# A change to a kernel

A Trainium2 kernel in Tile. Each change is traced through the code before it is run; then its result is given, and at the end why.

## The inputs

From the reference program:

~~~python
D_MODEL = 1024
BATCH = 1
SEQ = 512
DEPTH = 1
GRID_W = 64
CTX_LEN = 256
D_MIX = D_MODEL
RMS_EPS = 1e-6
A_WIDTH = D_MIX // 4
A_HEADS = 4
A_HD = A_WIDTH // A_HEADS
A_CONV = 4
LRU_C = 8.0
A_COLS = 2 * A_WIDTH
B_WIDTH = D_MIX // 4
B_HD = 64
B_HEADS = B_WIDTH // B_HD
DECAY_RANK = 64
ICLR_RANK = 64
GATE_RANK = 64
GN_EPS = 64e-5
B_COLS = 3 * B_WIDTH + DECAY_RANK + ICLR_RANK + GATE_RANK
B_SPLITS = (B_WIDTH, 2 * B_WIDTH, 3 * B_WIDTH, 3 * B_WIDTH + DECAY_RANK,
            3 * B_WIDTH + DECAY_RANK + ICLR_RANK)
C_WIDTH = D_MIX // 2
C_HD = 64
C_HEADS = C_WIDTH // C_HD
WIN_H = 8
WIN_W = 16
C_COLS = 3 * C_WIDTH
IN_COLS = A_COLS + B_COLS + C_COLS
N_EXPERTS = 32
TOP_K = 4
D_FF = D_MODEL
SWIGLU_ALPHA = 1.702
SWIGLU_LIMIT = 7.0
MOE_BLOCK = 128
kernel_name = 'hybrid_lru_rwkv7_natten_moe_dit'
~~~

The reference program's inputs, by name, type and shape:

~~~text
x: float32 [1, 512, 1024]
c: float32 [1, 1024]
ctx: float32 [1, 256, 1024]
c_ctx: float32 [1024]
ada_w: float32 [1, 1024, 6144]
ada_b: float32 [1, 6144]
norm_mix_g: float32 [1, 1024]
norm_ffn_g: float32 [1, 1024]
w_in: float32 [1, 1024, 3008]
w_out: float32 [1, 1024, 1024]
lru_conv_w: float32 [1, 2, 4, 256]
lru_conv_b: float32 [1, 2, 256]
lru_wr: float32 [1, 2, 4, 64, 64]
lru_br: float32 [1, 2, 256]
lru_wi: float32 [1, 2, 4, 64, 64]
lru_bi: float32 [1, 2, 256]
lru_lambda: float32 [1, 2, 256]
rwkv_mu: float32 [1, 2, 960]
rwkv_w0: float32 [1, 2, 256]
rwkv_w2: float32 [1, 2, 64, 256]
rwkv_a0: float32 [1, 2, 256]
rwkv_a2: float32 [1, 2, 64, 256]
rwkv_g2: float32 [1, 64, 256]
rwkv_kk: float32 [1, 256]
rwkv_ka: float32 [1, 256]
rwkv_rk: float32 [1, 4, 64]
rwkv_lnx_g: float32 [1, 256]
rwkv_lnx_b: float32 [1, 256]
na_rpb: float32 [1, 8, 15, 31]
router_w: float32 [1, 1024, 32]
router_b: float32 [1, 32]
moe_w_gu: float32 [1, 32, 1024, 2048]
moe_b_gu: float32 [1, 32, 2048]
moe_w_dn: float32 [1, 32, 1024, 1024]
moe_b_dn: float32 [1, 32, 1024]
final_g: float32 [1024]
~~~

## The kernel

This version passes the check below. Parts that the changes do not touch are left out, as marked.

~~~python
import contextlib
from contextlib import ExitStack
import numpy as np
import concourse.bass as bass
import concourse.tile as tile
from concourse import mybir
from concourse._compat import with_exitstack
from concourse.masks import make_identity
F32 = mybir.dt.float32
F32R = mybir.dt.float32r
BF16 = mybir.dt.bfloat16
I32 = mybir.dt.int32
# ... lines 13 to 18 left out
IOA = bass.IndirectOffsetOnAxis
D = 1024
N_TOK = 512
NCX = 256
NL = 512
T = NCX + NL
# ... lines 25 to 49 left out
class Mixer:
    def __init__(self, tc, I, ident):
        self.tc, self.I, self.ident, self.nc = tc, I, ident, tc.nc
    def pool(self, c, **k):
        return c.enter_context(self.tc.tile_pool(**k))
    def loads(self, ctx, right):
        nc, I, ident = self.nc, self.I, self.ident
        V, S_, P_, G_ = nc.vector, nc.scalar, nc.tensor, nc.gpsimd
# ... lines 58 to 60 left out
        xs = self.pool(p0, name="xs", bufs=1)
# ... lines 62 to 87 left out
        for n_, s_ in (('convb', 'lru_conv_b'), ('br', 'lru_br'), ('bi', 'lru_bi'), ('lam', 'lru_lambda'), ('w0', 'rwkv_w0'), ('a0', 'rwkv_a0')):
            prow(prb, n_, flat(I[s_][0]))
        for n_, s_ in (('kk', 'rwkv_kk'), ('ka', 'rwkv_ka'), ('lnxg', 'rwkv_lnx_g'), ('lnxb', 'rwkv_lnx_b')):
# ... lines 91 to 102 left out
        self.xs, self.pra, self.prb = xs, pra, prb
        self.mr = mp.tile([128, 3, 512], F32, name="mr")
        self.dp = self.pool(ctx, name="mdram", bufs=1, space=DRAM)
    def constants(self):
        nc, ident, mp, xs = self.nc, self.ident, self.mp, self.xs
        V, G_ = nc.vector, nc.gpsimd
# ... lines 109 to 148 left out
    def first_norm(self, ctx):
        nc, ident, mp, p0, x_sb, epsc = self.nc, self.ident, self.mp, self.p0, self.x_sb, self.epsc
        V, S_, P_, G_ = nc.vector, nc.scalar, nc.tensor, nc.gpsimd
        mm = P_.matmul
# ... lines 153 to 160 left out
        sg = mp.tile([128, 16], F32, name="csig")
# ... lines 162 to 207 left out
    def col(self, name, j=0):
# ... lines 209 to 213 left out
        self.sg = self.pool(self.ph, name="sg", bufs=2, side="right")
# ... lines 215 to 220 left out
        for c0, w in cols:
# ... lines 222 to 228 left out
        sl = slice(q * 128, (q + 1) * 128)
# ... lines 230 to 233 left out
        mm = self.nc.tensor.matmul
# ... lines 235 to 246 left out
    def projections(self, tasks):
# ... lines 248 to 253 left out
        def split(i):
# ... lines 255 to 264 left out
    def lru(self, pL, psL, xa, ga, yA):
        nc, mp = self.nc, self.mp
        V, S_, P_, G_ = nc.vector, nc.scalar, nc.tensor, nc.gpsimd
        mm = P_.matmul
        pb = self.pb
        lam = pb[:, PO['lam']:PO['lam'] + 4]
        sp8, e_, s_, s2, ac, nsp = (mp.tile([128, 4], F32, name=f"sp{i}") for i in range(6))
        S_.activation(e_, lam, AF.Abs)
        S_.activation(e_, e_, AF.Exp, scale=-1.0)
        V.tensor_scalar(s_, e_, 2.0, None, op0=ALU.add)
        V.reciprocal(s_, s_)
        V.tensor_tensor(s_, s_, e_, op=ALU.mult)
        V.tensor_tensor(s2, s_, s_, op=ALU.mult)
# ... lines 278 to 281 left out
        V.tensor_tensor(ac, ac, s_, op=ALU.mult)
        V.tensor_scalar(sp8, lam, -1.0, 0.0, op0=ALU.mult, op1=ALU.max)
        V.scalar_tensor_tensor(sp8, ac, 2.0, sp8, op0=ALU.mult, op1=ALU.add)
        V.tensor_scalar(sp8, sp8, 4.0, None, op0=ALU.mult)
        V.tensor_scalar(nsp, sp8, -1.0, None, op0=ALU.mult)
        yield
        for ct in range(2):
            qs = pL.tile([128, 2, T], F32, tag="qs", name="qs")
            aa, hx = [], []
            for d in range(2):
                dc = d * 2 + ct
                xc = pL.tile([128, T], F32, tag="xc", name="xc")
# ... lines 294 to 327 left out
            for d in range(2):
# ... lines 329 to 333 left out
                else:
                    V.tensor_tensor_scan(out=hsc[:, 0:NCX][:, ::-1], data0=y[:, 0:NCX][:, ::-1], data1=u[:, 0:NCX][:, ::-1], initial=0.0, op0=ALU.mult, op1=ALU.add)
                    V.tensor_tensor_scan(out=hsc[:, NCX:T][:, ::-1], data0=y[:, NCX:T][:, ::-1], data1=u[:, NCX:T][:, ::-1], initial=hsc[:, 0:1], op0=ALU.mult, op1=ALU.add)
# ... lines 337 to 343 stand in the diff
            S_.activation(z, z, AF.Tanh, scale=float(np.sqrt(2.0 / np.pi)))
            V.scalar_tensor_tensor(z, z, 1.0, g, op0=ALU.add, op1=ALU.mult)
            V.tensor_tensor(hs[0][:, NCX:T], hs[0][:, NCX:T], hs[1][:, NCX:T], op=ALU.add)
            V.scalar_tensor_tensor(yA[:, ct, :], z, 0.5, hs[0][:, NCX:T], op0=ALU.mult, op1=ALU.mult)
            yield
    def keys(self, tp, psE):
        nc, mp = self.nc, self.mp
        V, S_, P_, G_ = nc.vector, nc.scalar, nc.tensor, nc.gpsimd
        mm = P_.matmul
# ... lines 353 to 357 left out
            sq = tp.tile([128, T], F32, tag="st", name="sq")
# ... lines 359 to 366 left out
            nb = tp.tile([128, T], F32, tag="st", name="nb")
# ... lines 368 to 378 left out
        V.tensor_scalar(self.kah, ka, 0.5, None, op0=ALU.mult)
        V.tensor_scalar(self.ka1, ka, -0.5, 1.0, op0=ALU.mult, op1=ALU.add)
    def early(self, g, ep, psE, res):
        nc = self.nc
        V, S_, P_, G_ = nc.vector, nc.scalar, nc.tensor, nc.gpsimd
        mm = P_.matmul
# ... lines 385 to 388 left out
        P = ep.tile([64, 16, 16], F32, tag="P", name="P")
        for d in range(2):
# ... lines 391 to 401 left out
            sgm = ep.tile([128, 2, 128], F32, tag="sg", name="sg")
# ... lines 403 to 432 left out
            for hu in range(4):
                src = bass.AP(tensor=bad.tensor, offset=bad[d, 0:1, hu * 128:hu * 128 + 1].offset, ap=[[16 * 512 + 16, 8], [512, 16], [1, 16]])
# ... lines 435 to 472 left out
    def late(self, g, d, lp, psR, u, st):
        nc, ident = self.nc, self.ident
        V, S_, P_, G_ = nc.vector, nc.scalar, nc.tensor, nc.gpsimd
        mm = P_.matmul
# ... lines 477 to 484 left out
        X = t_("X", [128, 4, 128])
# ... lines 486 to 514 left out
        Y = t_("Y", [128, 4, 128])
# ... lines 516 to 526 left out
        V.tensor_tensor(X, hv(b), X, op=ALU.add)
# ... lines 528 to 531 left out
        V.tensor_tensor(XT, hv(b), XT, op=ALU.add)
# ... lines 533 to 536 left out
        Y = t_("Y", [128, 4, 128])
# ... lines 538 to 542 left out
        V.tensor_tensor(XT, hv(b), XT, op=ALU.add)
# ... lines 544 to 552 left out
        first = st['n'] == 0
# ... lines 554 to 612 left out
    def finish(self, fp, psR, yB):
        nc, ident = self.nc, self.ident
        V, S_, P_, G_ = nc.vector, nc.scalar, nc.tensor, nc.gpsimd
        mm = P_.matmul
# ... lines 617 to 620 left out
        V.tensor_scalar(sgl, sgl, 0.5, 0.5, op0=ALU.mult, op1=ALU.add)
        yt = fp.tile([128, 4, 2, 2, 64], F32, name="yt")
# ... lines 623 to 631 left out
        V.tensor_reduce(mean, yf, axis=AX.X, op=ALU.add)
        V.tensor_scalar(mean, mean, 1.0 / 64, None, op0=ALU.mult)
        V.tensor_tensor(yf, yf, mean.unsqueeze(2).to_broadcast([128, 16, 64]), op=ALU.subtract)
# ... lines 635 to 637 left out
        V.tensor_reduce(var, ysq, axis=AX.X, op=ALU.add)
        S_.activation(var, var, AF.Sqrt, scale=1.0 / 64, bias=self.epsc[:, 1:2])
        V.reciprocal(var, var)
        V.tensor_tensor(yf, yf, var.unsqueeze(2).to_broadcast([128, 16, 64]), op=ALU.mult)
# ... lines 642 to 674 left out
        V, G_ = nc.vector, nc.gpsimd
        cl = p.tile([128, 1], F32, name="cl")
        cli = p.tile([128, 1], I32, name="cli")
        G_.iota(cl, [[0, 1]], base=0, channel_multiplier=1, allow_small_or_imprecise_dtypes=True)
        V.tensor_copy(cli, cl)
        V.tensor_scalar(cli, cli, 15, None, op0=ALU.bitwise_and)
        V.tensor_copy(cl, cli)
        kc = p.tile([128, 32], F32, name="kc")
        G_.iota(kc, [[1, 32]], base=0, channel_multiplier=0, allow_small_or_imprecise_dtypes=True)
        st = p.tile([128, 1], F32, name="wst")
# ... lines 685 to 699 left out
    def attention(self, p, psA, yC):
        nc, ident = self.nc, self.ident
        V, S_, P_, G_ = nc.vector, nc.scalar, nc.tensor, nc.gpsimd
        mm = P_.matmul
# ... lines 704 to 729 left out
        W = {}
# ... lines 731 to 756 left out
        def turn(i):
            pe = W.pop(('pe', i))
            b = psA.tile([128, 512], F32, tag="t", name="t")
            for t in range(4):
                P_.transpose(b[:, t * 128:(t + 1) * 128], pe[:, t * 128:(t + 1) * 128], ident)
            pT = p.tile([128, 512], F32, tag="pT", name="pT")
            S_.copy(pT, b)
            W[('pT', i)] = pT
# ... lines 765 to 787 left out
    def heads(self, ctx, yA, yB, yC):
        nc, tc = self.nc, self.tc
        V, S_, P_, G_ = nc.vector, nc.scalar, nc.tensor, nc.gpsimd
# ... lines 791 to 800 left out
        sg = self.sg
# ... lines 802 to 804 left out
        pL = self.pool(sL, name="pL", bufs=1)
        psL = self.pool(sL, name="psL", bufs=2, space=PSUM)
        I = self.I
# ... lines 808 to 817 left out
            def f(bc, bl):
                S_.copy(xa[q][:, 0:NCX], bc[:, :NCX])
                S_.copy(xa[q][:, NCX:T], bl)
# ... lines 821 to 827 left out
        def shift(out, bnk, j, a, n, P=128):
# ... lines 829 to 832 left out
            def f(bc, bl):
                if ctxt:
                    shift(t, bc, j, 0, NCX, P)
                    shift(t, bl, j, NCX, NL, P)
                else:
                    shift(t, bl, j, 0, NL, P)
# ... lines 839 to 842 left out
            def f(bc, bl):
                t = sg.tile([128, T], F32, tag="st", name="st")
                o, i = grid(t[:, 0:NL], bl, 16)
                S_.activation(o, i, AF.Copy, scale=0.125)
                nc.sync.dma_start(self.qd[ct], t[:, 0:NL])
            return False, f
        def kv(bc, bl):
            t = sg.tile([128, T], F32, tag="st", name="st")
# ... lines 851 to 855 left out
            def f(bc, bl):
                nc.sync.dma_start(self.kd[ct], kv(bc, bl))
            return True, f
        def use_v(ct):
            def f(bc, bl):
                t = kv(bc, bl)
                vt = sg.tile([128, 9, 128], F32, tag="vt", name="vt", bufs=1)
                at = [0, 128] + [NCX + 128 * e for e in range(4)] + [NCX + 64 + 128 * e for e in range(3)]
                for i0, n in ((0, 4), (4, 4), (8, 1)):
                    b = self.psI.tile([128, 512], F32, tag="b", name="vT")
                    for i in range(n):
                        P_.transpose(b[:, i * 128:(i + 1) * 128], t[:, at[i0 + i]:at[i0 + i] + 128], self.ident)
                    V.tensor_copy(vt[:, i0:i0 + n, :], b[:, :n * 128].rearrange("p (i c) -> p i c", i=n))
                nc.sync.dma_start(self.vd[ct].rearrange("p (a c) -> p a c", a=9), vt)
# ... lines 870 to 883 left out
        for _ in range(4):
# ... lines 885 to 901 left out
        ep = self.pool(sE, name="ep", bufs=1)
# ... lines 903 to 912 left out
        for d in range(2):
            st = dict(n=0, S=[l1.tile([128, 2, 128], F32, name=f"S{d}{i}") for i in range(2)], G=[l1.tile([128, 2, 128], F32, name=f"G{d}{i}") for i in range(2)])
            for t in st['S'] + st['G']:
                G_.memset(t, 0.0)
            sts.append(st)
# ... lines 918 to 924 stand in the diff
        self.masks(pa1)
        sP = ctx.enter_context(ExitStack())
# ... lines 927 to 945 left out
    def modulations(self, p, ps):
        nc, I = self.nc, self.I
        V, G_ = nc.vector, nc.gpsimd
# ... lines 949 to 968 left out
    def output(self, right, yA, yB, yC, ex, ep):
        nc, I, ident = self.nc, self.I, self.ident
        V, S_, P_, G_ = nc.vector, nc.scalar, nc.tensor, nc.gpsimd
        mm = P_.matmul
        wo = []
        for c_ in range(2):
# ... lines 975 to 987 left out
        self.wl = {s: ex.load_w(s - NR) for s in SEQ_POS[:NS]}
        ych = [yA[:, 0], yA[:, 1], yB[:, 0], yB[:, 1]] + [yC[:, c_] for c_ in range(4)]
        st2 = op_.tile([128, 8], F32, name="st2")
        def route(i, h2):
# ... lines 992 to 997 left out
            ex.route_tile(i, h2T, ps.tile([128, 512], F32, tag="t", name="lg", bufs=2))
        last = None
        for i in range(4):
# ... lines 1001 to 1011 left out
            for hf in range(2):
                sl = slice(hf * 512, (hf + 1) * 512)
# ... lines 1014 to 1027 left out
        scr = [op_.tile([128, D], F32, tag="xr", name="scr", bufs=2) for _ in range(2)]
        p1 = op_.tile([128, D], F32, tag="xl", name="p1")
        ex.route(ep, lambda nm: ps.tile([128, 512], F32, tag="t", name=nm, bufs=2), [t[:, :NR * NR].rearrange("p (a b) -> p a b", a=NR) for t in scr] + [p1[:, :512].rearrange("p (a b) -> p a b", a=4)])
NE = 32
FF = 1024
NS = 1
# ... lines 1034 to 1044 stand in the diff
        self.w_gu, self.b_gu, self.w_dn, self.b_dn = (I[n][0] for n in ('moe_w_gu', 'moe_b_gu', 'moe_w_dn', 'moe_b_dn'))
    def constants(self, cp, zp, dp):
        nc = self.nc
        V, G_ = nc.vector, nc.gpsimd
        self.iota = cp.tile([128, 128], F32, name="iota")
        G_.iota(self.iota, [[1, 128]], base=0, channel_multiplier=0, allow_small_or_imprecise_dtypes=True)
        pf = cp.tile([128, 1], F32, name="pf")
# ... lines 1052 to 1057 stand in the diff
        V.memset(self.onesb, 1.0)
        self.ub = cp.tile([128, 128], BF16, name="ub")
        G_.affine_select(self.ub, self.onesb, pattern=[[1, 128]], compare_op=ALU.is_gt, fill=0.0, base=0, channel_multiplier=-1)
        self.q = q = cp.tile([128, 3], F32, name="q64")
        V.tensor_scalar(q[:, 0:1], pf, 64.0, None, op0=ALU.is_ge)
        V.tensor_scalar(q[:, 1:2], pf, 32.0, None, op0=ALU.is_ge)
# ... lines 1064 to 1069 stand in the diff
        s = 0
        while s < NE:
            e = s
            while e < NE and CAPS[e] == CAPS[s]:
                e += 1
            V.memset(self.caps[:, s:e], float(CAPS[s]))
# ... lines 1076 to 1081 stand in the diff
        V.tensor_copy(pd[:, :, :, 0], self.padtok.unsqueeze(2).to_broadcast([128, 5, NE]))
        nc.gpsimd.dma_start(self.tbl.rearrange("(j p) r c -> p j r c", p=128), pd)
        z = zp.tile([128, 256], F32, name="z")
        G_.memset(z, 0.0)
        for t in (self.acc, self.h2d):
            nc.gpsimd.dma_start(t[N_TOK:].rearrange("p (a b) -> p a b", a=4), z.unsqueeze(1).to_broadcast([128, 4, 256]))
        self.ordi = cp.tile([1, NE], I32, name="ordi")
# ... lines 1089 to 1097 stand in the diff
        wg = self.w_gu[e] if fixed else self.w_gu[bass.ds(e, 1)].rearrange("o d f -> (o d) f")
        wd = self.w_dn[e] if fixed else self.w_dn[bass.ds(e, 1)].rearrange("o d f -> (o d) f")
        tl = []
        for c_ in range(2):
            for off in (0, FF):
                t = self.ring().rearrange("p (k f) -> p k f", k=8)
                nc.sync.dma_start(t, wg[:, off + c_ * 512:off + (c_ + 1) * 512].rearrange("(k p) f -> p k f", p=128))
                tl.append(t)
        for c_ in range(2):
            t = self.ring().rearrange("p (q f) -> p q f", q=4)
# ... lines 1108 to 1123 stand in the diff
        self.rw = tp.tile([128, 8, NE], F32, name="rw")
        nc.scalar.dma_start(self.rw, self.I['router_w'][0].rearrange("(k p) e -> p k e", p=128))
        rb1 = tp.tile([1, NE], F32, name="rb1")
        nc.scalar.dma_start(rb1, self.I['router_b'][0:1])
# ... lines 1128 to 1137 left out
        V = nc.vector
# ... lines 1139 to 1147 left out
    def route(self, ep, bank, scr):
        nc, tc, tp = self.nc, self.tc, self.tp
        V, S_, P_, G_ = nc.vector, nc.scalar, nc.tensor, nc.gpsimd
# ... lines 1151 to 1159 left out
        ex = tp.tile([128, 4, 4], F32, name="ex")
# ... lines 1161 to 1169 left out
        V.tensor_tensor(pl1, pl1, mem, op=ALU.mult)
        V.tensor_scalar(pl1, pl1, -1.0, None, op0=ALU.add)
        P1 = scr[2]
        V.tensor_tensor(P1, iota.unsqueeze(1).to_broadcast([128, 4, 128]), pl1.unsqueeze(2).to_broadcast([128, 4, 128]), op=ALU.is_equal)
        V.tensor_reduce(sm, ex, axis=AX.X, op=ALU.add)
# ... lines 1175 to 1192 left out
        self.first = (fi, f1[:, 1:2])
# ... lines 1194 to 1196 left out
        V.scalar_tensor_tensor(key, cnt, float(NE), self.desc, op0=ALU.mult, op1=ALU.add)
        gt = scr[0]
        kk = key[:, NS:]
        V.tensor_tensor(gt, kk.unsqueeze(1).to_broadcast([128, NR, NR]), kk.unsqueeze(2).to_broadcast([128, NR, NR]), op=ALU.is_gt)
# ... lines 1201 to 1204 left out
        V.scalar_tensor_tensor(dv, ppv, float(NE), rank.unsqueeze(1).to_broadcast([128, 4, NE]), op0=ALU.mult, op1=ALU.add)
        dst = tp.tile([128, 16], F32, name="dst")
        dsti = self.dsti = ep.tile([128, 16], I32, name="dsti")
        for i in range(4):
# ... lines 1209 to 1214 stand in the diff
        V = nc.vector
        trow = self.trow = self.tbl.rearrange("s r c -> (s r) c")
        scat = []
        for i in range(4):
            for k in range(4):
                ins = nc.gpsimd.indirect_dma_start(out=trow, out_offset=IOA(ap=dsti[:, 4 * i + k:4 * i + k + 1], axis=0), in_=data[:, i, k, :], in_offset=None)
                for s in scat:
# ... lines 1222 to 1231 stand in the diff
        def idx(t, mul, col, name):
            o = ep.tile([128, NE], I32, name=name)
            if mul == 1:
                V.tensor_copy(o, t[:, :, 0])
            else:
                f = ep.tile([128, NE], F32, tag="idxf", name="idxf", bufs=2)
                V.scalar_tensor_tensor(f, t[:, :, 0], float(mul), self.q[:, col:col + 1].to_broadcast([128, NE]), op0=ALU.mult, op1=ALU.add)
                V.tensor_copy(o, f)
# ... lines 1240 to 1246 stand in the diff
                g = idx(t, 2, 0, nm)
# ... lines 1248 to 1253 stand in the diff
        V = nc.vector
        V.tensor_tensor(eq, rank[:, NS:].unsqueeze(1).to_broadcast([128, NR, NR]), self.iota[:, :NR].unsqueeze(2).to_broadcast([128, NR, NR]), op=ALU.is_equal)
        ordf = tp.tile([128, NE], F32, name="ordf")
        V.tensor_tensor(tmp, eq, self.iota[:, NS:NE].unsqueeze(1).to_broadcast([128, NR, NR]), op=ALU.mult)
# ... lines 1258 to 1263 stand in the diff
        V.tensor_copy(cnts[:, NR:], cnt[:, :NS])
        ovf = self.ovf
        ovi = tp.tile([1, NE], I32, name="ovi")
# ... lines 1267 to 1269 left out
        V.tensor_scalar(ovi, ovi, 6, None, op0=ALU.arith_shift_right)
        V.tensor_copy(ovf[:, 0], ovi)
        V.memset(ovf[:, 3], 1.0)
        V.tensor_tensor_scan(out=ovf[:, 1], data0=ovf[:, 3], data1=ovf[:, 0], initial=0.0, op0=ALU.mult, op1=ALU.add)
        V.tensor_copy(self.toti, ovf[:, 1, NE - 1:NE])
        V.tensor_tensor(ovf[:, 2], ovf[:, 0], ovf[:, 1], op=ALU.subtract)
        V.scalar_tensor_tensor(ovf[:, 2], ovf[:, 2], 64.0, self.caps[0:1], op0=ALU.mult, op1=ALU.add)
# ... lines 1277 to 1431 stand in the diff
            it = scr[0:1, 128:128 + 3 * NI].rearrange("p (a b) -> p a b", a=3)
            m = scr[0:1, 512:512 + NQ * NE].rearrange("p (a b) -> p a b", a=NQ)
            iti = xp.tile([1, 3, NI], I32, name="xiti")
            bc = lambda r: q[:, r, :].unsqueeze(1).to_broadcast([1, NQ, NE])
            fb = lambda v: v.unsqueeze(2).to_broadcast([1, NQ, NE])
            for a in range(0, NI, NQ):
                V.tensor_tensor(m, fb(ii[:, a:a + NQ]), bc(1), op=ALU.is_ge)
                V.tensor_reduce(pos[:, a:a + NQ], m, axis=AX.X, op=ALU.add)
                for o, r in ((1, 2), (2, 3)):
                    V.tensor_tensor(m, self.iota[0:1, :NE].unsqueeze(1).to_broadcast([1, NQ, NE]), fb(pos[:, a:a + NQ]), op=ALU.is_equal)
                    V.tensor_tensor(m, m, bc(r), op=ALU.mult)
                    V.tensor_reduce(it[:, o, a:a + NQ], m, axis=AX.X, op=ALU.add)
# ... lines 1444 to 1453 stand in the diff
                for j in range(2):
# ... lines 1455 to 1461 stand in the diff
        'rwkv_lnx_g', 'rwkv_lnx_b', 'na_rpb', 'router_w', 'router_b', 'moe_w_gu', 'moe_b_gu',
        'moe_w_dn', 'moe_b_dn', 'final_g']
_OUTS = [((1, N_TOK, D), 'float32')]
@with_exitstack
def tile_block(ctx: ExitStack, tc: tile.TileContext, I, out: bass.AP):
    nc = tc.nc
    V, S_, G_ = nc.vector, nc.scalar, nc.gpsimd
    pool = lambda c, **k: c.enter_context(tc.tile_pool(**k))
    cp = pool(ctx, name="cp", bufs=1)
    dp = pool(ctx, name="dp", bufs=1, space=DRAM)
    ident = cp.tile([128, 128], F32, name="ident")
    make_identity(nc, ident)
    ex = Experts(tc, I, ident)
    m = Mixer(tc, I, ident)
    right = ctx.enter_context(ExitStack())
# ... lines 1477 to 1480 left out
    left = ctx.enter_context(ExitStack())
    m.mq = pool(left, name="mq", bufs=1)
    with tc.tile_pool(name="zp", bufs=1) as zp:
        m.loads(ctx, right)
# ... lines 1485 to 1490 stand in the diff
    ep = pool(ctx, name="m_one", bufs=1)
    ex.mod5b = ep.tile([128, D], F32, name="mod5b")
    with ExitStack() as mo:
# ... lines 1494 to 1507 stand in the diff
        nc.sync.dma_start(t, ex.acc[a * 128:(a + 1) * 128])
        S_.activation(o, t, AF.Square, accum_out=st[:, a:a + 1])
        S_.activation(st[:, 4 + a:5 + a], st[:, a:a + 1], AF.Sqrt, scale=1.0 / D, bias=st[:, 8:9])
# ... lines 1511 to 1530 left out
~~~

## The check

Each version is built for the chip and then run in the instruction-level simulator with its race detector on. The run must end, and the outputs must be finite and agree with the reference within bounds. A version can fail by a data race, a semaphore race, a deadlock, NaN or inf, wrong values, a read of memory that it has not written, or a refusal by the build. The simulator fills memory that was never written with NaN and refuses most reads of bytes that still belong to an earlier tile. Tile gives a tile its slot at its first write; tiles of one tag take their slots in the order in which the code first writes them, while other ready work may be reordered; a deadlock over slots is found when the kernel is built.

## Change 1, to the kernel above

~~~diff
--- before.py
+++ after.py
@@ -337,7 +337,7 @@
                 hs.append(hsc)
                 yield
             g = ga[ct]
-            z = pL.tile([128, NL], F32, tag="z", name="z")
+            z = pL.tile([128, T], F32, tag="xc", name="z")[:, :NL]
             S_.activation(z, g, AF.Square)
             V.tensor_scalar(z, z, 0.044715, 1.0, op0=ALU.mult, op1=ALU.add)
             V.tensor_tensor(z, z, g, op=ALU.mult)
@@ -918,7 +918,7 @@
         pa = self.pool(sE, name="pa", bufs=2)
         pa1 = self.pool(sE, name="pa1", bufs=1)
         sW = ctx.enter_context(ExitStack())
-        aw2 = self.pool(sW, name="aw2", bufs=3, side="right")
+        aw2 = self.pool(sW, name="aw2", bufs=2, side="right")
         psM = self.pool(sE, name="psM", bufs=1, space=PSUM)
         psR = self.pool(sE, name="psR", bufs=3, space=PSUM)
         psA = self.pool(sE, name="psA", bufs=1, space=PSUM)
@@ -1034,11 +1034,16 @@
 NR = NE - NS
 NI = 64
 CAPS = [224, 192, 160] + [128] * 4 + [96] * 9 + [64] * 13 + [32] * 2 + [128] * NS
+PARTS = {224: (128, 96), 192: (128, 64), 160: (96, 64)}
+SIG7 = float(1.0 / (1.0 + np.exp(-1.702 * 7.0)))
+SPLIT = 96
 assert len(CAPS) == NE
-SEQ_POS = list(range(NR, NE)) + [16,17,7,18,19,8,20,0,21,22,9,23,1,24,10,2,25,11,3,26,12,4,27,13,5,28,14,6,15,29,30]
+SEQ_POS = list(range(NR, NE)) + [12, 20, 0, 27, 21, 1, 28, 22, 2, 26, 3, 25, 4, 24, 5, 23, 6, 19, 7, 18, 8, 17, 9, 16, 10, 15, 11, 14, 13, 29, 30]
 assert sorted(SEQ_POS) == list(range(NE))
 NSLOT = 640
 WB = 8
+def tiles(n):
+    return 1 if n > 64 else 128 // n
 class Experts:
     def __init__(self, tc, I, ident):
         self.tc, self.I, self.ident, self.nc = tc, I, ident, tc.nc
@@ -1052,6 +1057,7 @@
         G_.iota(pf, [[0, 1]], base=0, channel_multiplier=1, allow_small_or_imprecise_dtypes=True)
         self.tok = cp.tile([128, 4], F32, name="tokid")
         G_.iota(self.tok, [[128, 4]], base=0, channel_multiplier=1, allow_small_or_imprecise_dtypes=True)
+        self.pe = cp.tile([128, 1], F32, name="pe")
         self.padtok = cp.tile([128, 1], F32, name="padtok")
         V.tensor_scalar(self.padtok, pf, float(N_TOK), None, op0=ALU.add)
         self.onesb = cp.tile([128, 128], BF16, name="onesb")
@@ -1064,6 +1070,7 @@
         V.tensor_scalar(q[:, 2:3], pf, 96.0, None, op0=ALU.is_ge)
         V.tensor_tensor(q[:, 1:2], q[:, 1:2], q[:, 2:3], op=ALU.add)
         V.tensor_tensor(q[:, 1:2], q[:, 1:2], q[:, 0:1], op=ALU.add)
+        V.scalar_tensor_tensor(self.pe, q[:, 1:2], -32.0, pf, op0=ALU.mult, op1=ALU.add)
         self.desc = cp.tile([128, NE], F32, name="desc")
         V.tensor_scalar(self.desc, self.iota[:, :NE], -1.0, float(NE - 1), op0=ALU.mult, op1=ALU.add)
         self.caps = cp.tile([128, NE], F32, name="capsrow")
@@ -1076,6 +1083,7 @@
             s = e
         self.tbl = dp.tile([NSLOT, NE, 2], F32, name="tbl")
         self.acc = dp.tile([N_TOK + 128, D], F32, name="acc")
+        self.xe = dp.tile([NI, 1], F32, name="xe")
         self.h2d = dp.tile([N_TOK + 128, D], F32, name="h2d")
         pd = zp.tile([128, 5, NE, 2], F32, name="paddata")
         G_.memset(pd, 0.0)
@@ -1089,9 +1097,14 @@
         self.ovf = cp.tile([1, 4, NE], F32, name="ovf")
         self.toti = cp.tile([1, 1], I32, name="toti")
     def open_ring(self, c):
-        self.wp = c.enter_context(self.tc.tile_pool(name="m_w", bufs=WB))
+        self.pools, self.turn = [c.enter_context(self.tc.tile_pool(name="m_w", bufs=WB))], 0
+    def widen_ring(self, c):
+        self.pools.append(c.enter_context(self.tc.tile_pool(name="m_w2", bufs=1)))
+        self.turn = WB
     def ring(self):
-        return self.wp.tile([128, 4096], F32, tag="w", name="w")
+        p = self.pools[int(self.turn == WB)]
+        self.turn = (self.turn + 1) % (WB + 1) if len(self.pools) > 1 else 0
+        return p.tile([128, 4096], F32, tag="w", name="w")
     def load_w(self, e):
         nc = self.nc
         fixed = isinstance(e, int)
@@ -1108,16 +1121,24 @@
             nc.sync.dma_start(t, wd[c_ * 512:(c_ + 1) * 512].rearrange("(q p) f -> p q f", p=128))
             tl.append(t)
         return tl
-    def load_b(self, e):
+    def biases(self, cp, zp):
         nc = self.nc
-        fixed = isinstance(e, int)
-        bb = self.bp.tile([128, 3072], F32, tag="bb", name="bb")
-        b = bb[0:1]
-        es = slice(e, e + 1) if fixed else bass.ds(e, 1)
-        nc.sync.dma_start(b[:, :2048], self.b_gu[es])
-        nc.sync.dma_start(b[:, 2048:], self.b_dn[es])
-        nc.gpsimd.partition_broadcast(bb, b)
-        return bb
+        V, S_, G_ = nc.vector, nc.scalar, nc.gpsimd
+        self.b3 = b3 = cp.tile([96, 3 * FF], BF16, name="b3")
+        t = zp.tile([96, 3 * FF], F32, name="b3t")
+        for j in range(3):
+            nc.scalar.dma_start(t[j * 32:(j + 1) * 32, :2 * FF], self.b_gu)
+            nc.scalar.dma_start(t[j * 32:(j + 1) * 32, 2 * FF:], self.b_dn)
+        S_.copy(b3, t)
+        G_.tensor_tensor(t, t, b3, op=ALU.subtract)
+        S_.copy(b3[32:64], t[32:64])
+        S_.copy(b3[64:96], t[64:96])
+        G_.tensor_tensor(t[64:96], t[64:96], b3[64:96], op=ALU.subtract)
+        S_.copy(b3[64:96], t[64:96])
+    def pick(self, col):
+        t = self.sp.tile([96, 128], BF16, tag="pick", name="pick", bufs=1)
+        self.nc.vector.tensor_scalar(t, self.onesb[0:96], col, None, op0=ALU.mult)
+        return t
     def open_router(self, c):
         nc = self.nc
         tp = self.tp = c.enter_context(self.tc.tile_pool(name="m_r", bufs=1, side="right"))
@@ -1209,6 +1230,7 @@
             V.tensor_tensor(oh[:, i], oh[:, i], dv[:, i, :].unsqueeze(1).to_broadcast([128, 4, NE]), op=ALU.mult)
         V.tensor_reduce(dst, oh.rearrange("p i k e -> p (i k) e"), axis=AX.X, op=ALU.add)
         V.tensor_copy(dsti, dst)
+        self.sel = ep.tile([96, NE], F32, name="sel")
         self.order(rank, cnt, gt, scr[1])
     def tables(self, ep):
         nc, tc, data, dsti = self.nc, self.tc, self.data, self.dsti
@@ -1222,10 +1244,11 @@
                     tc.declare_no_dep(ins.ins, s.ins, reason="distinct rows")
                 scat.append(ins)
         S, G = {}, {}
-        for base, n in ((0, 128), (0, 64), (128, 64), (0, 32), (64, 32), (128, 32), (192, 32)):
+        for base, n in ((0, 128), (128, 96), (0, 64), (128, 64), (96, 64), (0, 32)):
             t = ep.tile([128, NE, 2], F32, name=f"s{base}_{n}")
-            for j in range(128 // n):
-                ins = nc.scalar.dma_start(t[j * n:(j + 1) * n], self.tbl[base:base + n])
+            for j in range(tiles(n)):
+                r = max(n, 128) if tiles(n) == 1 else n
+                ins = nc.scalar.dma_start(t[j * r:(j + 1) * r], self.tbl[base:base + r])
                 for s in scat:
                     tc.add_manual_dep(ins.ins, s.ins.name, mybir.DependencyInfo(mybir.DependencyClass.Sync, mybir.DependencyReason.DATA), reason="slot rows")
             S[(base, n)] = t
@@ -1240,7 +1263,7 @@
             return o
         for (b0, n), t in S.items():
             nm = f"i{b0}_{n}"
-            if n == 128:
+            if n > 64:
                 g = idx(t, 1, 0, nm)
                 G[(b0, n)] = (g, g)
             elif n == 64:
@@ -1248,6 +1271,7 @@
                 G[(b0, n)] = (g, g)
             else:
                 G[(b0, n)] = (idx(t, 2, 1, nm + "g"), idx(t, 4, 1, nm + "s"))
+        S[(0, 96)], G[(0, 96)] = S[(0, 128)], G[(0, 128)]
         self.S, self.G = S, G
     def order(self, rank, cnt, eq, tmp):
         nc, tp = self.nc, self.tp
@@ -1258,6 +1282,7 @@
         V.tensor_reduce(ordf[:, :NR], tmp, axis=AX.X, op=ALU.add)
         V.tensor_copy(ordf[:, NR:], self.iota[:, :NS])
         V.tensor_copy(self.ordi, ordf[0:1, :])
+        V.tensor_scalar(self.sel, ordf[0:96], self.pe[0:96], None, op0=ALU.is_equal)
         cnts = tp.tile([128, NE], F32, name="cnts")
         V.tensor_tensor(tmp, eq, cnt[:, NS:].unsqueeze(1).to_broadcast([128, NR, NR]), op=ALU.mult)
         V.tensor_reduce(cnts[:, :NR], tmp, axis=AX.X, op=ALU.add)
@@ -1277,155 +1302,184 @@
         V.tensor_copy(ovf[:, 3], ordf[0:1])
     def open_groups(self, c):
         pool = lambda **k: c.enter_context(self.tc.tile_pool(**k))
-        self.bp = pool(name="m_b", bufs=2)
-        self.sp = pool(name="m_s", bufs=2)
+        self.sp = pool(name="m_s", bufs=1)
         self.pgu = pool(name="m_pgu", bufs=4, space=PSUM)
         self.py = pool(name="m_py", bufs=2, space=PSUM)
         self.pt = pool(name="m_pt", bufs=2, space=PSUM)
-    def gather(self, subs):
+    def halves(self, name, shape, bufs, split):
+        n = shape[1] * shape[2]
+        h = self.sp.tile([128, n], F32R if split else F32, tag=name + "h", name=name, bufs=bufs[0])
+        l = self.sp.tile([128, n], F32R, tag=name + "l", name=name, bufs=bufs[1]) if split else None
+        return [t.rearrange("p (a b) -> p a b", a=shape[1]) if t is not None else None for t in (h, l)]
+    def fill(self, parts, sel, src):
+        h, l = parts
+        self.nc.scalar.copy(sel(h), src)
+        if l is not None:
+            self.nc.vector.tensor_tensor(sel(l), src, sel(h), op=ALU.subtract)
+    def gather(self, subs, split):
         nc, sp, pt, ident = self.nc, self.sp, self.pt, self.ident
         X = []
         for n, gi, si, gate in subs:
-            P = 128 if n == 128 else 2 * n
-            if n == 128:
-                xg = sp.tile([128, 1024], F32, tag="big", name="xg", bufs=1)
+            big = n > 64
+            P = n if big else 2 * n
+            if big:
+                xg = sp.tile([P, 1024], F32, tag="big", name="xg", bufs=2)
             else:
-                xg = sp.tile([P, 512], F32, tag="xgs", name="xg", bufs=2)
-            gv = self.h2d if n == 128 else self.h2d.rearrange("t (h f) -> (t h) f", h=2)
+                xg = sp.tile([P, 512], F32, tag="xgs", name="xg", bufs=1)
+            gv = self.h2d if big else self.h2d.rearrange("t (h f) -> (t h) f", h=2)
             nc.gpsimd.indirect_dma_start(out=xg, out_offset=None, in_=gv, in_offset=IOA(ap=gi[:P], axis=0))
-            xT = sp.tile([128, 8, n], F32, tag="xT128" if n == 128 else "xTs", name="xT", bufs=1 if n == 128 else 2)
-            if n == 128:
+            x = self.halves("x" if big else "xs", [128, 8, n], (2, 2 if big else 1), split)
+            if big:
                 for hf in range(2):
                     p = pt.tile([128, 512], F32, tag="t", name="pxt")
                     for q in range(4):
-                        nc.tensor.transpose(p[:, q * 128:(q + 1) * 128], xg[:, (hf * 4 + q) * 128:(hf * 4 + q + 1) * 128], ident)
-                    nc.scalar.copy(xT[:, hf * 4:(hf + 1) * 4, :], p.rearrange("p (q t) -> p q t", q=4))
+                        nc.tensor.transpose(p[:, q * n:(q + 1) * n], xg[:, (hf * 4 + q) * 128:(hf * 4 + q + 1) * 128], ident[:P, :P])
+                    self.fill(x, lambda t: t[:, hf * 4:(hf + 1) * 4, :], p[:, :4 * n].rearrange("p (q t) -> p q t", q=4))
             else:
                 p = pt.tile([128, 512], F32, tag="t", name="pxt")
                 for q in range(4):
                     nc.tensor.transpose(p[:, q * P:(q + 1) * P], xg[:, q * 128:(q + 1) * 128], ident[:P, :P])
-                nc.scalar.copy(xT.rearrange("p (h q) t -> p q h t", h=2), p[:, :4 * P].rearrange("p (q h t) -> p q h t", q=4, h=2))
-            X.append(xT)
+                self.fill(x, lambda t: t.rearrange("p (h q) t -> p q h t", h=2), p[:, :4 * P].rearrange("p (q h t) -> p q h t", q=4, h=2))
+            X.append(x)
         return X
-    def group(self, subs, wts, bb, X=None):
+    def weights(self, w, split):
+        if not split:
+            return w, None
+        h, l = (self.sp.tile([128, 512], F32R, tag=n, name=n, bufs=4) for n in ("wh", "wl"))
+        self.nc.scalar.copy(h, w)
+        self.nc.vector.tensor_tensor(l, w, h, op=ALU.subtract)
+        return h, l
+    def product(self, o, x, w, start):
+        mm = self.nc.tensor.matmul
+        if x[1] is None:
+            mm(o, x[0], w[0], start=start, stop=False)
+        else:
+            mm(o, x[0], w[0], start=start, stop=False)
+            mm(o, x[0], w[1], start=False, stop=False)
+            mm(o, x[1], w[0], start=False, stop=False)
+    def group(self, subs, wts, pick, X, split):
         nc, sp, pt, ident, mod5b = self.nc, self.sp, self.pt, self.ident, self.mod5b
         V = nc.vector
-        if X is None:
-            X = self.gather(subs)
-        aTs = [[None, None] for _ in subs]
-        for c_ in range(2):
-            Wg, Wu = wts[2 * c_], wts[2 * c_ + 1]
+        at = lambda parts, f: [f(t) if t is not None else None for t in parts]
+        acts, aTs = ([[None, None] for _ in subs] for _ in range(2))
+        def turn(c_):
             for x, (n, gi, si, gate) in enumerate(subs):
-                T_ = 128 // n
-                w = 512 // T_
-                xT = X[x]
-                if T_ == 1:
-                    g = self.pgu.tile([128, 512], F32, tag="gu", name="g")
-                    u = self.pgu.tile([128, 512], F32, tag="gu", name="u")
-                else:
-                    gu = self.pgu.tile([128, 512], F32, tag="gu", name="gu")
-                    g, u = gu[:, :w], gu[:, w:2 * w]
-                for o, W in ((g, Wg), (u, Wu)):
-                    for k in range(8):
-                        for t in range(T_):
-                            nc.tensor.matmul(o[t * n:(t + 1) * n], xT[:, k, :], W[:, k, t * w:(t + 1) * w], start=(k == 0), stop=(k == 7))
-                gs = sp.tile([128, 512], F32, tag="gs", name="gs", bufs=1)[:, :w]
-                us = sp.tile([128, 512], F32, tag="us", name="us", bufs=1)[:, :w]
-                for t in range(T_):
-                    r = slice(t * n, (t + 1) * n)
-                    o = c_ * 512 + t * w
-                    V.tensor_tensor(gs[r], g[r], bb[r, o:o + w], op=ALU.add)
-                V.tensor_scalar(gs, gs, 7.0, None, op0=ALU.min)
-                sg = sp.tile([128, 512], F32, tag="sg", name="sg", bufs=1)[:, :w]
-                nc.scalar.activation(sg, gs, AF.Sigmoid, scale=1.702)
-                for t in range(T_):
-                    r = slice(t * n, (t + 1) * n)
-                    o = FF + c_ * 512 + t * w
-                    V.tensor_tensor(us[r], u[r], bb[r, o:o + w], op=ALU.add)
-                V.tensor_scalar(us, us, 7.0, -7.0, op0=ALU.min, op1=ALU.max)
-                V.tensor_tensor(gs, gs, sg, op=ALU.mult)
-                act = sp.tile([128, 512], F32, tag="act", name="act", bufs=4)[:, :w]
-                V.scalar_tensor_tensor(act, us, 1.0, gs, op0=ALU.add, op1=ALU.mult)
-                aTs[x][c_] = act
-        for c_ in range(2):
-            for x, (n, gi, si, gate) in enumerate(subs):
-                T_ = 128 // n
-                w = 512 // T_
-                act = aTs[x][c_]
+                T_ = tiles(n)
+                w, R = 512 // T_, n * T_
                 m = w // 128
                 p = pt.tile([128, 512], F32, tag="t", name="pat")
                 for s_ in range(m):
-                    nc.tensor.transpose(p[:, s_ * 128:(s_ + 1) * 128], act[:, s_ * 128:(s_ + 1) * 128], ident)
-                aT = sp.tile([128, 4, n], F32, tag="aT128" if n == 128 else "aTs", name="aT", bufs=2 if n == 128 else 4)
-                nc.scalar.copy(aT.rearrange("p (t s) k -> p s t k", t=T_), p[:, :w].rearrange("p (s t k) -> p s t k", s=m, t=T_))
-                aTs[x][c_] = aT
+                    nc.tensor.transpose(p[:, s_ * R:(s_ + 1) * R], acts[x][c_][:, s_ * 128:(s_ + 1) * 128], ident[:R, :R])
+                aT = aTs[x][c_] = self.halves("a", [128, 4, n], (2, 2), split)
+                self.fill(aT, lambda t: t.rearrange("p (t s) k -> p s t k", t=T_), p[:, :m * R].rearrange("p (s t k) -> p s t k", s=m, t=T_))
+        for c_ in range(2):
+            gu = []
+            for n, gi, si, gate in subs:
+                T_ = tiles(n)
+                w = 512 // T_
+                if T_ == 1:
+                    gu.append([self.pgu.tile([128, 512], F32, tag="gu", name="gu") for _ in range(2)])
+                else:
+                    b = self.pgu.tile([128, 512], F32, tag="gu", name="gu")
+                    gu.append([b[:, :w], b[:, w:2 * w]])
+            for j in range(2):
+                if c_ and j:
+                    turn(0)
+                b0 = j * FF + c_ * 512
+                for k in range(8):
+                    W = self.weights(wts[2 * c_ + j][:, k, :], split)
+                    for x, (n, gi, si, gate) in enumerate(subs):
+                        T_ = tiles(n)
+                        w = 512 // T_
+                        for t in range(T_):
+                            self.product(gu[x][j][t * n:(t + 1) * n], at(X[x], lambda v: v[:, k, :]), at(W, lambda v: v[:, t * w:(t + 1) * w]), k == 0)
+                for x, (n, gi, si, gate) in enumerate(subs):
+                    T_ = tiles(n)
+                    w = 512 // T_
+                    for t in range(T_):
+                        nc.tensor.matmul(gu[x][j][t * n:(t + 1) * n], pick[:, :n], self.b3[:, b0 + t * w:b0 + (t + 1) * w], start=False, stop=True)
+            for x, (n, gi, si, gate) in enumerate(subs):
+                T_ = tiles(n)
+                w, R = 512 // T_, n * T_
+                g, u = gu[x]
+                sg = sp.tile([128, 512], F32, tag="sg", name="sg")[:R, :w]
+                nc.scalar.activation(sg, g[:R], AF.Sigmoid, scale=1.702)
+                act = sp.tile([128, 512], F32, tag="act", name="act", bufs=2)[:R, :w]
+                V.tensor_scalar(act, u[:R], 7.0, -7.0, op0=ALU.min, op1=ALU.max)
+                V.tensor_scalar(sg, sg, SIG7, None, op0=ALU.min)
+                V.scalar_tensor_tensor(sg, g[:R], 7.0, sg, op0=ALU.min, op1=ALU.mult)
+                V.scalar_tensor_tensor(act, act, 1.0, sg, op0=ALU.add, op1=ALU.mult)
+                acts[x][c_] = act
         Y = []
-        for n, gi, si, gate in subs:
-            T_ = 128 // n
-            if T_ == 1:
-                Y.append([self.py.tile([128, 512], F32, tag="y", name="y") for _ in range(2)])
-            else:
-                Y.append([self.py.tile([128, 512], F32, tag="y", name="y")[:, :1024 // T_]])
+        for x, (n, gi, si, gate) in enumerate(subs):
+            yt = lambda: self.py.tile([128, 512], F32, tag="y", name="y") if x == 0 else self.pgu.tile([128, 512], F32, tag="gu", name="y")
+            Y.append([yt()[:n] for _ in range(2)] if n > 64 else [yt()[:, :1024 // tiles(n)]])
         for c_ in range(2):
-            Wd = wts[4 + c_]
-            for x, (n, gi, si, gate) in enumerate(subs):
-                T_ = 128 // n
-                aT = aTs[x][c_]
-                for q in range(4):
-                    st, en = (c_ == 0 and q == 0), (c_ == 1 and q == 3)
-                    if T_ == 1:
-                        for j in range(2):
-                            nc.tensor.matmul(Y[x][j], aT[:, q, :], Wd[:, q, j * 512:(j + 1) * 512], start=st, stop=en)
-                    else:
-                        w = 1024 // T_
-                        for t in range(T_):
-                            nc.tensor.matmul(Y[x][0][t * n:(t + 1) * n], aT[:, q, :], Wd[:, q, t * w:(t + 1) * w], start=st, stop=en)
+            if c_:
+                turn(c_)
+            for q in range(4):
+                for hf in range(2):
+                    W = self.weights(wts[4 + c_][:, q, hf * 512:(hf + 1) * 512], split)
+                    for x, (n, gi, si, gate) in enumerate(subs):
+                        T_ = tiles(n)
+                        w = 512 if T_ == 1 else 1024 // T_
+                        for t in range(512 // w):
+                            c0 = hf * (512 // w) + t
+                            o = Y[x][c0] if T_ == 1 else Y[x][0][c0 * n:(c0 + 1) * n]
+                            self.product(o, at(aTs[x][c_], lambda v: v[:, q, :]), at(W, lambda v: v[:, t * w:(t + 1) * w]), c_ == 0 and q == 0)
         for x, (n, gi, si, gate) in enumerate(subs):
-            T_ = 128 // n
-            w = 1024 // T_
-            ys = sp.tile([128, w], F32, tag="big" if n == 128 else "yss", name="ys", bufs=1)
+            T_ = tiles(n)
+            w = 512 if T_ == 1 else 1024 // T_
+            for t in range(1024 // w):
+                o = Y[x][t] if T_ == 1 else Y[x][0][t * n:(t + 1) * n]
+                nc.tensor.matmul(o, pick[:, :n], self.b3[:, 2 * FF + t * w:2 * FF + (t + 1) * w], start=False, stop=True)
+        for x, (n, gi, si, gate) in enumerate(subs):
+            T_ = tiles(n)
+            w, R = 1024 // T_, n * T_
+            ys = sp.tile([128, w], F32, tag="big" if T_ == 1 else "yss", name="ys", bufs=2 if T_ == 1 else 1)[:R]
             if T_ == 1:
                 for j in range(2):
-                    V.tensor_tensor(ys[:, j * 512:(j + 1) * 512], Y[x][j], bb[:, 2 * FF + j * 512:2 * FF + (j + 1) * 512], op=ALU.add)
+                    c = slice(j * 512, (j + 1) * 512)
+                    V.scalar_tensor_tensor(ys[:, c], Y[x][j], gate[:n], mod5b[:n, c], op0=ALU.mult, op1=ALU.mult)
             else:
                 for t in range(T_):
                     r = slice(t * n, (t + 1) * n)
-                    V.tensor_tensor(ys[r], Y[x][0][r], bb[r, 2 * FF + t * w:2 * FF + (t + 1) * w], op=ALU.add)
-            for t in range(T_):
-                r = slice(t * n, (t + 1) * n)
-                V.scalar_tensor_tensor(ys[r], ys[r], gate[r], mod5b[r, t * w:(t + 1) * w], op0=ALU.mult, op1=ALU.mult)
+                    V.scalar_tensor_tensor(ys[r], Y[x][0][r], gate[r], mod5b[r, t * w:(t + 1) * w], op0=ALU.mult, op1=ALU.mult)
             av = self.acc if T_ == 1 else self.acc.rearrange("t (h f) -> (t h) f", h=T_)
-            nc.gpsimd.indirect_dma_start(out=av, out_offset=IOA(ap=si, axis=0), in_=ys, in_offset=None, compute_op=ALU.add)
-    def load_at(self, s):
-        e = self.nc.sync.value_load(self.ordi[0:1, s:s + 1], min_val=0, max_val=NE - 1)
-        return self.load_w(e), self.load_b(e)
+            nc.gpsimd.indirect_dma_start(out=av, out_offset=IOA(ap=si[:R], axis=0), in_=ys, in_offset=None, compute_op=ALU.add)
     def run(self, wl, ep):
         nc, tc = self.nc, self.tc
-        first = [(128, self.first[0], self.first[0], self.first[1])]
-        X = self.gather(first)
-        bb = self.load_b(0)
+        items = [(SEQ_POS[0], [(128, self.first[0], self.first[0], self.first[1])])]
+        X = self.gather(items[0][1], True)
         self.tables(ep)
-        self.group(first, wl[SEQ_POS[0]], bb, X)
         for s in SEQ_POS[NS:]:
-            wts, bb = self.load_at(s)
-            subs, base, left = [], 0, CAPS[s]
-            while left:
-                n = 128 if left >= 128 else (64 if left >= 64 else 32)
+            subs, base = [], 0
+            for n in PARTS.get(CAPS[s], (CAPS[s],)):
                 gi, si = self.G[(base, n)]
                 subs.append((n, gi[:, s:s + 1], si[:, s:s + 1], self.S[(base, n)][:, s, 1:2]))
                 base += n
-                left -= n
-            if subs[0][0] == 128:
-                self.group(subs[:1], wts, bb)
-                subs = subs[1:]
-            if subs:
-                self.group(subs, wts, bb)
+            items.append((s, subs))
+        big = lambda q: sum(p[0] > 64 for p in q)
+        for i, (s, subs) in enumerate(items):
+            wts = self.load_w(e) if i else wl[s]
+            cur = X
+            pick = self.pick(self.sel[:, s:s + 1])
+            ahead = False
+            if i + 1 < len(items):
+                s2, subs2 = items[i + 1]
+                e = nc.sync.value_load(self.ordi[0:1, s2:s2 + 1], min_val=0, max_val=NE - 1)
+                ahead = big(subs) + big(subs2) <= 2
+                if ahead:
+                    X = self.gather(subs2, CAPS[s2] >= SPLIT)
+            self.group(subs, wts, pick, cur, CAPS[s] >= SPLIT)
+            if i + 1 < len(items) and not ahead:
+                X = self.gather(subs2, CAPS[s2] >= SPLIT)
         n_over = nc.values_load(self.toti[0:1, 0:1], min_val=0, max_val=NI)
         V = nc.vector
         q = self.ovf[0:1]
         with tc.If(n_over > 0), tc.tile_pool(name="m_x", bufs=1) as xp:
             NQ = 16
-            scr = self.sp.tile([128, 1024], F32, tag="big", name="xscr", bufs=1)
+            scr = self.sp.tile([128, 1024], F32, tag="big", name="xscr", bufs=2)
             ii = scr[0:1, 0:NI]
             nc.gpsimd.iota(ii, [[1, NI]], base=0, channel_multiplier=0, allow_small_or_imprecise_dtypes=True)
             pos = scr[0:1, 64:64 + NI]
@@ -1444,10 +1498,14 @@
             V.scalar_tensor_tensor(it[:, 1, :], ii, 64.0, it[:, 1, :], op0=ALU.mult, op1=ALU.add)
             V.scalar_tensor_tensor(it[:, 0, :], it[:, 1, :], float(NE), pos, op0=ALU.mult, op1=ALU.add)
             V.tensor_copy(iti, it)
+            nc.sync.dma_start(self.xe.rearrange("q o -> o q"), it[:, 2, :])
             with tc.For_i(0, n_over, 1) as i:
                 r0 = nc.sync.value_load(iti[0:1, 0, bass.ds(i, 1)], min_val=0, max_val=(NSLOT - 64) * NE + NE - 1)
                 e = nc.sync.value_load(iti[0:1, 2, bass.ds(i, 1)], min_val=0, max_val=NE - 1)
-                wts, bb = self.load_w(e), self.load_b(e)
+                wts = self.load_w(e)
+                ec = xp.tile([96, 1], F32, name="xec")
+                nc.sync.dma_start(ec, self.xe[bass.ds(i, 1)].to_broadcast([96, 1]))
+                V.tensor_scalar(ec, ec, self.pe[0:96], None, op0=ALU.is_equal)
                 sl = xp.tile([128, 2], F32, name="xsl")
                 f = xp.tile([128, 1], F32, name="xf")
                 gi = xp.tile([128, 1], I32, name="xgi")
@@ -1455,7 +1513,8 @@
                     nc.sync.dma_start(sl[j * 64:(j + 1) * 64], self.trow[bass.ds(r0, 64, NE)])
                 V.scalar_tensor_tensor(f, sl[:, 0:1], 2.0, self.q[:, 0:1], op0=ALU.mult, op1=ALU.add)
                 V.tensor_copy(gi, f)
-                self.group([(64, gi, gi, sl[:, 1:2])], wts, bb)
+                sub = [(64, gi, gi, sl[:, 1:2])]
+                self.group(sub, wts, self.pick(ec), self.gather(sub, False), False)
 _INS = ['x', 'c', 'ctx', 'c_ctx', 'ada_w', 'ada_b', 'norm_mix_g', 'norm_ffn_g', 'w_in', 'w_out',
         'lru_conv_w', 'lru_conv_b', 'lru_wr', 'lru_br', 'lru_wi', 'lru_bi', 'lru_lambda',
         'rwkv_mu', 'rwkv_w0', 'rwkv_w2', 'rwkv_a0', 'rwkv_a2', 'rwkv_g2', 'rwkv_kk', 'rwkv_ka', 'rwkv_rk',
@@ -1485,6 +1544,7 @@
         ex.constants(cp, zp, dp)
         m.constants()
         m.first_norm(ctx)
+        ex.biases(cp, zp)
     with ExitStack() as mx:
         m.heads(mx, yA, yB, yC)
     left.close()
@@ -1494,14 +1554,14 @@
         ex.open_ring(mo)
         m.output(right, yA, yB, yC, ex, ep)
         right.close()
-        fg = pool(ctx, name="fgp", bufs=1, side="right").tile([128, D], F32, name="fg")
-        S_.dma_start(fg[0:1], I['final_g'].rearrange("(o d) -> o d", o=1))
-        G_.partition_broadcast(fg, fg[0:1])
         ex.open_groups(mo)
         ex.run(m.wl, ep)
     fp = pool(ctx, name="fin", bufs=1)
     st = fp.tile([128, 9], F32, name="fst")
     V.memset(st[:, 8:9], 1e-6)
+    fg = fp.tile([128, D], F32, name="fg")
+    S_.dma_start(fg[0:1], I['final_g'].rearrange("(o d) -> o d", o=1))
+    G_.partition_broadcast(fg, fg[0:1])
     for a in range(4):
         t = fp.tile([128, D], F32, name="ft", bufs=4)
         o = fp.tile([128, D], F32, name="fo", bufs=4)
~~~

### Trace

1. Hunks in order.
 - `z` moves from its own tag to tag `xc` in `pL`; `aw2` drops from `bufs=3` to `bufs=2`.
 - New `PARTS`, `SIG7`, `SPLIT`, `tiles`, a new `SEQ_POS`.
 - `pe` in `cp`; DRAM tile `xe`; the ring becomes a list of pools.
 - `load_b` gives way to `biases` (`b3` in `cp`, `b3t` in `zp`) and `pick`.
 - `sel` in `ep`; slot tables (base, n) are changed.
 - `open_groups` drops `m_b`; `m_s` gets new tags; `gather`, `group` and `run` are rewritten with F32R splits.
 - The overflow loop fetches its expert number for the bias pick through `xe`; `fg` moves from a right-side pool to `fin`.

2. `z` on `xc`. `pL` has `bufs=1`, so `z` waits until the last `xc` of both `d` trips is released, and the next `ct`'s `xc` waits for `z`. Is an `xc` still needed after `z`? The printed lines after it read only `g`, `z` and `hs`. The body at lines 294 to 327 is left out. Nothing printed makes a cycle.

3. Expert selection. `q[:, 1:2]` is (p≥32)+(p≥96)+(p≥64), which is p//32, and `scalar_tensor_tensor(self.pe, q[:, 1:2], -32.0, pf, ...)` gives p%32. `sel[p,s]` is 1 where `ordf[s] == p%32`, so rows e, 32+e and 64+e are chosen. `ordf` is complete before the read: columns 0..30 from the reduce, column 31 from `iota[:, :NS]`. `pick` is bf16 0/1, [96,128].

4. `biases`. All 96 rows of `b3` get the high part. `t` then holds the remainder, rows 32..63 and 64..95 get the middle part, `t[64:96]` loses it, and rows 64..95 get the low part. The three rows sum to the bias, and the operands start at 0, 32 and 64. The contraction over 96 rows delivers the bias; closed.

5. Slot tables. Cap 224 takes (0,128),(128,96); 192 takes (0,128),(128,64); 160 takes (0,96),(96,64); 128, 96, 64 and 32 take base 0. The loop builds six tables and `S[(0, 96)]` aliases (0,128). For n = 96, `r = 128`, so `tbl[128:256]` fills all rows within 640. `gi[:P]`, `si[:R]` and `gate[:n]` cut to 96. Every key exists.

6. PSUM. Pools use 4+2+2 = 8 banks. In a 64-slot part, g and u share a bank. Can u's `start` clear g's bits mid-group? For `j=0` all eight k and the bias matmul with `stop=True` come before `j=1` starts, so g is finished. Parts t=0 and t=1 lie on partitions 0–63 and 64–127, in different quadrants. For Y, `c0` walks distinct partition ranges, and each starts only at `c_ == 0 and q == 0`. Closed by the loop order.

7. Slots over time at position 0 (parts 128 and 96). Four `gu` tiles fill `c_=0`. The `c_=1` tiles wait for the two `act` chains, which depend on no later work. `act` has 2 buffers, both held by `c_=0`; `turn(0)` reads them before `c_=1` writes new ones. `ah`/`al` have 2; the first Y pass reads them before `turn(1)`. Y for x=1 takes two `gu` slots after `c_=1` is consumed. No cycle.

8. Lookahead. Trip 0: 31 then 12, 1+1 ≤ 2, so both `xh` slots are used. Trip 2: 20 then 0 is 0+2. Middle: 1 then 28 holds two `xsh`. Late: 10 then 15 is 1+1. Last: `i+1 < len(items)` is false, so no gather. Split flags match: item 0 is gathered with True and CAPS[31] = 128 ≥ 96. `e`, read on trip i, feeds `load_w(e)` on trip i+1.

9. Activation. `min(sigmoid(1.702g), SIG7)` equals the sigmoid of the clipped g because it is monotone; times `min(g,7)` it gives the old product. Each VectorE instruction has at most one PSUM tensor input, as the Trainium skill on PSUM demands.

10. F32R operands. `h` and `l` are written as F32R by `copy` and `tensor_tensor`. Positions 1 and 2 (caps 192 and 160) have a 64-slot part under split, so an F32R matmul writes `gu[x][j][64:128]`. The Trainium skill on PSUM says float32r matmuls force col_grp to all columns; it does not say whether an output starting at partition 64 is then refused. This stays an open risk.

11. SBUF space while `m_x` is open. `m_s` per partition:
 - 8192 each for `xh`, `xl`, `wh`, `wl`, `big`: 40960.
 - 4096 each for `xsh`, `ah`, `al`, `act`: 16384.
 - 2048 each for `xsl`, `xgs`, `yss`, `sg`: 8192; `pick` 256.
 - Sum 65792. The ring is 8 × 16384 = 131072.

12. The pools around it. `cp`: ident and iota 1024, four small columns (`pf`, `tok`, `pe`, `padtok`) 128, `onesb` and `ub` 512, `q` 32, `desc` and `caps` 256, `b3` 6144, `ovf` 512, `ordi` 128, `toti` 32; sum 8768. `ep`: `mod5b` 4096, `dsti` 64, `sel` 128, six tables 1536, seven index tiles 896, `idxf` 256; sum 6976. `m_x`: `iti` 768 and four 32-byte tiles (`xec`, `xsl`, `xf`, `xgi`); sum 896.
 Total: 65792 + 131072 + 8768 + 6976 + 896 = 213504 bytes.

13. The limit. The Trainium skill on SBUF gives 224 KiB less 16 KiB of descriptor scratch, about 208 KiB, or 212992 bytes. The sum is 512 over, before any tile from left-out lines (`data`, the `first` tiles, mixer pools on `ctx`).

14. Does the same count admit the passing version? Old `m_s`: `big`, `xgs`, `xT128`, `xTs`, `aT128`, `aTs` 24576, `gs`/`us`/`sg` 6144, `act` 8192, `yss` 2048 = 40960. `m_b` 24576, ring 131072, `fg` 4096, `cp` 2592, `ep` 4096+64+1792+1408+256 = 7616, `m_x` 864. Total 211776, which fits with about 1,200 to spare before any tile from left-out lines. The change adds 6144+32+256+128+32 and removes 4096+256+512, a net 1728, more than that slack. The sum agrees with the passing code and puts the new one over. Does any pool close first? `m_s` and the ring sit on `mo`, which is still open inside `run`; `cp` and `ep` sit on `ctx`; `widen_ring` is not called. Nothing gives the bytes back.

15. Remaining place: `xe` is written from `it[:, 2, :]` and read by `self.xe[bass.ds(i, 1)]`. Both go through one DRAM tile, so Tile orders them.

16. Dataflow, slots and PSUM groups close. The strongest fault is the space count in steps 11 to 14: placing `m_x` needs at least 213504 of about 212992 bytes, on every schedule and at build time. The F32R output at partition 64 would, if refused, also be met in the build. The forecast is a refusal by the build for lack of SBUF space; the doubt is that the limit is given as approximate and the overshoot is small.

Verdict before the run: the build refuses it (chance of passing: 24 in 100).

### Result

The version was refused by the build.

~~~text
ValueError: Not enough space for pool "m_x" with 0.875 kb per partition, max_allocated=0 in MemoryType.SB. There was 0.03125 kb per partition left
  Pool allocated at kernel.py:1480
  line 1588, in kernel: tile_block(tc, args, outs[0])
~~~

## Trying a fix

Steps 11 to 14 found it: `m_x` needs 0.875 kb, 896 bytes, while 0.03125 kb, 32 bytes, is left, so 864 are missing. Letting narrow `ys` share the equally wide `xgs` slot frees 2048 bytes without giving up the split or the lookahead.

~~~diff
--- before.py
+++ after.py
@@ -1437,5 +1437,5 @@
             T_ = tiles(n)
             w, R = 1024 // T_, n * T_
-            ys = sp.tile([128, w], F32, tag="big" if T_ == 1 else "yss", name="ys", bufs=2 if T_ == 1 else 1)[:R]
+            ys = sp.tile([128, w], F32, tag="big" if T_ == 1 else "xgs", name="ys", bufs=2 if T_ == 1 else 1)[:R]
             if T_ == 1:
                 for j in range(2):
~~~

Dropping tag `yss` leaves 2080 bytes for a pool of 896. Each narrow `xg` is read only by its transposes, which come before the next narrow `ys` in the code; that `ys` is released by its scatter before the following gather. So one slot makes no cycle. The remaining risk lies behind the refusal: the F32R outputs at partition 64, the `xe` broadcast in the loop, or numerical bounds. Chance of passing: 79 in 100.

The patched version was refused by the build.

~~~text
DOES NOT COMPILE: (Matmult: I-8136)Source Kernel "kernel:"File "kernel.py",line 1357 [INTERNAL_ERROR] [NCC_IXCG864] ISA check failed
 6# 0x000055BEA5B5059B in bin/walrus_driver
[cut]
~~~

### A second try, on top of the first

The first fault is gone: the pools now fit, and the back end shows the one it hid, the risk that step 10 left open. The message, cut at its end, names a `Matmult` at line 1357. Counted from the hunk headers, that is the first `mm(o, x[0], w[0], ...)` of the split branch in `product`, new with the change. Caps 192 and 160 each have a 64-slot part under split. `tiles(64)` is 2, so an F32R matmul writes `gu[x][j][64:128]`; Y does the same. The Trainium skill on PSUM says float32r matmuls force all column groups, which likely cannot start at partition 64. A repair must start every split output at partition 0. Parts (96, 96) and (80, 80) keep both capacities, F32R and the sharing of weights.

~~~diff
--- before.py
+++ after.py
@@ -1035,5 +1035,5 @@
 NI = 64
 CAPS = [224, 192, 160] + [128] * 4 + [96] * 9 + [64] * 13 + [32] * 2 + [128] * NS
-PARTS = {224: (128, 96), 192: (128, 64), 160: (96, 64)}
+PARTS = {224: (128, 96), 192: (96, 96), 160: (80, 80)}
 SIG7 = float(1.0 / (1.0 + np.exp(-1.702 * 7.0)))
 SPLIT = 96
@@ -1245,5 +1245,5 @@
                 scat.append(ins)
         S, G = {}, {}
-        for base, n in ((0, 128), (128, 96), (0, 64), (128, 64), (96, 64), (0, 32)):
+        for base, n in ((0, 128), (128, 96), (0, 64), (96, 96), (80, 80), (0, 32)):
             t = ep.tile([128, NE, 2], F32, name=f"s{base}_{n}")
             for j in range(tiles(n)):
@@ -1272,5 +1272,6 @@
             else:
                 G[(b0, n)] = (idx(t, 2, 1, nm + "g"), idx(t, 4, 1, nm + "s"))
-        S[(0, 96)], G[(0, 96)] = S[(0, 128)], G[(0, 128)]
+        for n in (96, 80):
+            S[(0, n)], G[(0, n)] = S[(0, 128)], G[(0, 128)]
         self.S, self.G = S, G
     def order(self, rank, cnt, eq, tmp):
~~~

Every split part now exceeds 64 slots, so `tiles` gives 1 and each F32R output starts at partition 0. Tables stay six; `tbl[96:224]` and `tbl[80:208]` lie within 640 rows. Neighbours of both positions hold no big part, so the lookahead count stays 2, and `gu` use equals cap 224's. Tag `xsl` vanishes, so space falls. Risks: whether 80 or 96 output partitions are accepted for F32R, and a later numerical or race fault not yet reached. Chance of passing: 77 in 100.

The patched version passed the check.

The run confirms both cures together; it was a check, not a run on a chip. The run before it shows that sharing `xgs` alone clears the space refusal. Whether the second patch alone would pass was not tried: without `xsl`, 2048 bytes return, so sharing `xgs` may no longer be needed. That a repair "must start every split output at partition 0" is also more than the runs show. "the lookahead count stays 2" is false: around caps 192 and 160 it rises from 1 to 2, still allowed. Given up are the 64-slot parts there and a separate slot for narrow `ys`. Leaving 64-slot parts unsplit is another possible repair.

## Why change 1 failed

Two rules decide. SBUF must hold every pool open at each pool's allocation; the Trainium skill on SBUF gives the budget. The passing kernel had room because its `cp` lacked `b3`. Dropping `m_b` returns 24576 bytes, but `m_s` grows by 24832 and takes them all back. The 6144 bytes of `b3` then outweigh the 4096 of `fg` and the 768 saved on slot tables and index tiles.

The second rule is likely that an F32R matmul is kept to outputs that start at partition 0; the last two runs fit it. The Trainium skill on PSUM gives the likely ground: float32r matmuls force the column groups, and an output's start partition is its column tile. The runs do not separate the start partition from the 64-column stationary operand, which the patch also removed from split matmuls. The passing kernel placed parts at partitions 32, 64 and 96 too, but its operands were plain F32.

On a chip. The build refuses this version, so no program exists and nothing reaches a chip.

The trace in hindsight. Steps 10 to 14 decided it, and they hold. Step 14's net growth of 1728 recounts. The true shortage exceeds step 13's 512 by 352 bytes, which fits its proviso about left-out lines and an approximate limit. Step 2 rested partly on left-out lines. Step 10's open risk proved real: once space sufficed, the back end refused a split matmul, and the patched version, whose split parts all exceed 64 slots, passed. The data flow of steps 3 to 9 was run in the patched version, with other parts for caps 192 and 160.

To carry over. When a change swaps a pool for constants that stay open to the end, total every pool open at each pool's allocation, each tag at its largest tile times `bufs`, and run the same sum on the passing kernel to learn its slack. When it also changes an operand's dtype, check every matmul's shape and output start partition against that dtype's rules, since one refusal by the build can hide the next.
